# A change to a kernel

A Trainium2 kernel in raw Bass. Each change is traced through the code before it is run; then its result is given, and at the end why.

## The inputs

From the reference program:

~~~python
D_MODEL = 1024
BATCH = 1
SEQ = 256
DEPTH = 2
HEAD_DIM = 64
GDN_HEADS = 6
RET_HEADS = 4
MLSTM_HEADS = 6
GDN_WIDTH = GDN_HEADS * HEAD_DIM
RET_WIDTH = RET_HEADS * HEAD_DIM
MLSTM_WIDTH = MLSTM_HEADS * HEAD_DIM
D_MIX = GDN_WIDTH + RET_WIDTH + MLSTM_WIDTH
CONV_WIDTH = 4
CHUNK = 64
ROPE_BASE = 10000.0
N_GROUPS = 4
EXPERTS_PER_GROUP = 8
N_EXPERTS = N_GROUPS * EXPERTS_PER_GROUP
TOP_K = 2
D_EXPERT = D_MODEL // 4
EPS = 1e-6
IN_SPLITS = (3 * GDN_WIDTH, GDN_WIDTH, GDN_HEADS, GDN_HEADS,
             RET_WIDTH, RET_WIDTH, RET_WIDTH, RET_WIDTH,
             2 * MLSTM_WIDTH, MLSTM_WIDTH, MLSTM_WIDTH, MLSTM_HEADS, MLSTM_HEADS)
D_IN_PROJ = sum(IN_SPLITS)
kernel_name = 'hymba_style_gdn_retention_mlstm_hmoe'
_drawn_inputs = setup_inputs
def setup_inputs(seed: int = 0) -> dict:
    key = jax.random.key(seed)
    ks = jax.random.split(key, 24)
    f32 = jnp.float32
    L = DEPTH
    def normal(k, shape, scale):
        return scale * jax.random.normal(k, shape, f32)
    def gain(k, shape):
        return 1.0 + 0.02 * jax.random.normal(k, shape, f32)
    a_init = jax.random.uniform(ks[4], (L, GDN_HEADS), f32, 1.0, 16.0)
    dt = jnp.exp(jax.random.uniform(ks[5], (L, GDN_HEADS), f32, math.log(1e-3), math.log(1e-1)))
    dt_bias = dt + jnp.log(-jnp.expm1(-dt))
    f_bias = jnp.linspace(3.0, 6.0, MLSTM_HEADS, dtype=f32)[None, :] + normal(ks[10], (L, MLSTM_HEADS), 0.1)
    return {
        'x': normal(ks[0], (BATCH, SEQ, D_MODEL), 1.0),
        'norm_mix': gain(ks[1], (L, D_MODEL)),
        'w_in': normal(ks[2], (L, D_MODEL, D_IN_PROJ), D_MODEL ** -0.5),
        'gdn_conv': normal(ks[3], (L, CONV_WIDTH, 3 * GDN_WIDTH), CONV_WIDTH ** -0.5),
        'gdn_a_log': jnp.log(a_init),
        'gdn_dt_bias': dt_bias,
        'gdn_norm': gain(ks[6], (L, GDN_WIDTH)),
        'ret_norm': gain(ks[7], (L, RET_WIDTH)),
        'mlstm_conv': normal(ks[8], (L, CONV_WIDTH, 2 * MLSTM_WIDTH), CONV_WIDTH ** -0.5),
        'mlstm_i_bias': normal(ks[9], (L, MLSTM_HEADS), 0.1),
        'mlstm_f_bias': f_bias,
        'mlstm_norm': gain(ks[11], (L, MLSTM_WIDTH)),
        'w_out': normal(ks[12], (L, D_MIX, D_MODEL), D_MIX ** -0.5),
        'norm_ffn': gain(ks[13], (L, D_MODEL)),
        'router_group': normal(ks[14], (L, D_MODEL, N_GROUPS), D_MODEL ** -0.5),
        'router_expert': normal(ks[15], (L, D_MODEL, N_EXPERTS), D_MODEL ** -0.5),
        'router_bias': normal(ks[16], (L, N_EXPERTS), 0.01),
        'expert_gate': normal(ks[17], (L, N_EXPERTS, D_MODEL, D_EXPERT), D_MODEL ** -0.5),
        'expert_up': normal(ks[18], (L, N_EXPERTS, D_MODEL, D_EXPERT), D_MODEL ** -0.5),
        'expert_down': normal(ks[19], (L, N_EXPERTS, D_EXPERT, D_MODEL), D_EXPERT ** -0.5),
        'norm_final': gain(ks[20], (D_MODEL,)),
    }
def setup_inputs(seed=0):
    import zlib
    import numpy as np
    out = dict(_drawn_inputs(seed))
    spreads = {}
    factors = {'ret_norm': 4.353,
     'mlstm_i_bias': 64.0,
     'norm_final': 25.769,
     'gdn_norm': 8.326,
     'mlstm_norm': 3.984,
     'router_bias': 3.616,
     'norm_ffn': 2.793}
    for name, (base, spread) in spreads.items():
        noise = np.random.default_rng([zlib.crc32(name.encode()), seed]).standard_normal(out[name].shape)
        drawn = base * np.exp(spread * noise) if base else spread * noise
        out[name] = __import__('jax').numpy.asarray(drawn.astype(out[name].dtype))
    for name, factor in factors.items():
        out[name] = (out[name] * factor).astype(out[name].dtype)
    return out
~~~

## The kernel

This version passes the check below. Parts that the changes do not touch are left out, as marked.

~~~python
from contextlib import ExitStack
import math
import concourse.bass as bass
from concourse import mybir
F32 = mybir.dt.float32
BF16 = mybir.dt.bfloat16
U32 = mybir.dt.uint32
I32 = mybir.dt.int32
ALU = mybir.AluOpType
ACT = mybir.ActivationFunctionType
AX_X = mybir.AxisListType.X
P = 128
LAYERS = 2
D = 1024
T = 256
TT = T // P
KD = D // P
HD = 64
GH, RH, MH = 6, 4, 6
GP, RP, MP = GH // 2, RH // 2, MH // 2
MIX = GP + RP + MP
CONV = 4
GROUPS, PER_GROUP = 4, 8
EXPERTS = GROUPS * PER_GROUP
DE = D // 4
EPS = 1e-6
RING = 12
SPARE = 4
SLOT = 2048
COLS = SLOT // KD
QUADS = EXPERTS // 4
CAP = P // 4
MAXROUND = T // CAP
COUNT = T + CAP
NEG = -1e30
QK_SCALE = HD ** -0.5
GW, RW, MW = GH * HD, RH * HD, MH * HD
C_Z = 3 * GW
C_B = C_Z + GW
C_RQ = C_B + 2 * GH
C_RV = C_RQ + 2 * RW
C_RG = C_RV + RW
C_MQ = C_RG + RW
C_MV = C_MQ + 2 * MW
C_MO = C_MV + MW
C_I = C_MO + MW
D_IN = C_I + 2 * MH
NG = 2 * GH + 2 * MH
PROJ = [("gatesT", [(C_B, 2 * GH), (C_I, 2 * MH)])]
# ... lines 50 to 56 left out
GATE_TILES = [(0, 1), (2,), (3, 4), (5, 6), (7,)]
SLOT_OF = {name: i for i, (name, _) in enumerate(PROJ)}
WIDTH = {name: sum(n for _, n in cols) for name, cols in PROJ}
NPROJ = len(PROJ)
NMIX = NPROJ + D // COLS
NMOE = 3 * EXPERTS
WIDE = RING + SPARE
LAP = 4
assert NMIX == 2 * RING and LAP * 12 % WIDE == 0 and QUADS % LAP == 0 and D_IN == 4120
CONST = ["ident", "cum", "ncum", "nsuffix", "before", "ones", "nones", "headsum", "swap"]
LEVELS = [2 ** i for i in range(7)]
PAR = {}
# ... lines 69 to 72 left out
    _at += _n
NPAR = _at
NCONST = len(CONST) * P + T + 384 + 2 * T + COUNT + 8
LN_EXP = "natural_log_exp_and_others"
def psum_plan():
    order = [("hT", i) for i in range(4)] + ["gatesT", ("gdn", 0), "gates"] + [("gdn", s) for s in range(1, 5)]
    order += ["rows", "cols", ("gate", 0), ("gate", 1), ("beta", 0), ("beta", 1)] + [("nrm", s) for s in range(3)]
    order += [("vt", p) for p in range(GP)] + [("dec", 0)]
    for h in range(GH):
        if h == 2:
            order += [("gate", 2)]
        if h % 2 == 0 and h // 2 + 1 < GP:
            order += [("dec", h // 2 + 1)]
        order += [("kq0", h), ("kq1", h)]
    order += [("gate", 3)] + [("A", g) for g in range(3)] + [("gate", 4)] + [("X", 0, g) for g in range(3)]
    for lev in range(1, 7):
        order += [("W", lev, g) for g in range(3)] + [("Z", lev, g) for g in range(3)]
        if lev < 6:
            order += [("X", lev, g) for g in range(3)]
    order += ["u1", ("rqk", 0), "t1", "u2", ("rqk", 1)] + [("o", p) for p in range(GP)] + [("on", p) for p in range(GP)]
    order += [("rsw", 0), ("rsw", 1)] + [("mqk", s) for s in range(3)] + [("rv", 0), ("mv", 0)]
    order += [("rs", h) for h in range(RH)] + [("mdec", 0), ("mv", 1), ("o", 3), ("o", 4), ("mv", 2), ("on", 3), ("on", 4)]
    order += [("ms", 0), ("ms", 1), ("em", 0), ("mdec", 1), ("ms", 2), ("ms", 3), ("em", 1), ("em", 2)]
    banks = [i % 8 for i in range(len(order))]
    last = [("o", 5), ("mdec", 2), ("ms", 4), ("ms", 5), ("o", 6), ("on", 5), ("o", 7), ("on", 6), ("on", 7)]
    last += [("h2T", i) for i in range(4)] + ["logitsT", "logits", "rank"]
    banks += [n for n in range(D // COLS)] + [4 + i % 4 for i in range(len(last) - 1)] + [6]
    return list(zip(order + [("wo", n) for n in range(D // COLS)] + last, banks))
def trunk(nc, x_in, consts, level_masks, params, w_mix, router_w, e_gate, e_up, e_down, gain_final, out):
# ... lines 102 to 105 left out
    with ExitStack() as ctx:
        def sb(name, shape, dt=F32):
            return ctx.enter_context(nc.sbuf_tensor(name, shape, dt))
        def sem(name):
            return ctx.enter_context(nc.semaphore(name))
        ring = sb("ring", [P, RING, SLOT])
        x = sb("x", [P, TT, D])
        xn = sb("xn", [P, TT * D])
# ... lines 114 to 126 left out
        kq = sb("kq", [P, GH * 2 * 384])
# ... lines 128 to 130 left out
        rows = sb("rows", [P, T])
# ... lines 132 to 137 left out
        ss = sb("ss", [P, 8])
# ... lines 139 to 142 left out
        beta = sb("beta", [P, TT, GH])
# ... lines 144 to 160 left out
        def c(name):
            return cst[:, CONST.index(name), :]
        def pv(name, i=0, n=1):
            a, _ = PAR[name]
            return par[:, a + i:a + i + n]
        xn3 = xn[:, :].rearrange("p (t d) -> p t d", t=TT)
        hT3 = hT[:, :].rearrange("p (k t) -> p k t", k=KD)
        mixT = xn[:, :].rearrange("p (c t) -> p c t", c=MIX)
        raw3 = raw[:, :].rearrange("p (c t) -> p c t", c=9)
        Amat = raw[:, 0:12 * P].rearrange("p (m t) -> p m t", m=12)
        XT = xxt[:, 0:12 * P].rearrange("p (m t) -> p m t", m=12)
        X = xxt[:, 12 * P:24 * P].rearrange("p (m t) -> p m t", m=12)
        sqn = xxt[:, 0:6 * T].rearrange("p (c t) -> p c t", c=6)
        rn = xxt[:, 6 * T:12 * T].rearrange("p (c t) -> p c t", c=6)
        KQ = kq[:, :].rearrange("p (h a t) -> p h a t", h=GH, a=2)
        betab = kq[:, 5 * 768:6 * 768].rearrange("p (c t) -> p c t", c=3)
        HAL = T + 4
# ... lines 178 to 197 left out
        PwT = kq[:, 384:640]
        sg = kq[:, 640:896]
        hmid = kq[:, 896:1152]
        hmT = kq[:, 1152:1408].rearrange("p (f s) -> p f s", f=2)
        part = [kq[:, 1408 + 1024 * i:1408 + 1024 * (i + 1)].bitcast(BF16).rearrange("p (t d) -> p t d", t=TT) for i in range(3)]
        rest = hT[:, :].rearrange("p (t d) -> p t d", t=TT)
        gfin = kq[:, 0:D]
        fin = shared[:, 0:TT * D].rearrange("p (t d) -> p t d", t=TT)
        junk = xn[:, 0:D]
        ps = ctx.enter_context(nc.psum_tensor("ps", [P, 8, 512], F32))
        first = sem("layer_first")
        full = [sem(f"bank_full{b}") for b in range(8)]
        free = [sem(f"bank_free{b}") for b in range(8)]
# ... lines 211 to 247 left out
        gate_ready = sem("gate_ready")
# ... lines 249 to 262 left out
        acc_init = sem("acc_init")
        acc_last = sem("acc_last")
        x_out = sem("x_out")
        last = sem("layer_last")
        const_in = sem("const_in")
        sumsq = sem("sumsq")
        x_loaded = sem("x_loaded")
        init_done = sem("init_done")
        par_in = sem("par_in")
        rw_in = sem("rw_in")
        lvl_in = sem("lvl_in")
        par_ready = sem("par_ready")
        routed = sem("routed")
# ... lines 276 to 294 left out
        gfin_in = sem("gfin_in")
        out_ready = sem("out_ready")
        out_done = sem("out_done")
        per_layer = range(first.num, last.num + 1)
        def rounds_done(eng, rounds):
            return eng.snap(rounds, min_val=0, max_val=MAXROUND * QUADS * LAYERS)
        def end_of_layer(eng, l):
            eng.sem_inc(layer_end, 1)
            eng.wait_ge(layer_go, l + 1)
        block = ctx.enter_context(nc.Block())
        @block.sync
        def _(sync):
            sync.dma_start(x[:, :, :], x_in).then_inc(x_loaded, 16)
            sync.dma_start(shapes[:, :], consts).then_inc(const_in, 16)
            with sync.Fori(0, LAYERS) as l:
                start = l * (NMIX + SPARE + NMOE)
                for i in range(NMIX):
                    s = i % RING
                    n = WIDTH[PROJ[i][0]] if i < NPROJ else COLS
                    sync.wait_ge(slots_free, start + i + 1)
                    dst = ring[:, s, :].rearrange("p (k c) -> p k c", k=KD)
                    src = w_mix[l, i].rearrange("p (k c) -> p k c", k=KD)
                    if n == COLS:
                        dst, src = ring[:, s, :], w_mix[l, i]
                    else:
                        dst, src = dst[:, :, 0:n], src[:, :, 0:n]
                    sync.dma_start(dst, src).then_inc(arrived[s], 16)
                with sync.Fori(0, QUADS // LAP) as lap:
                    for u in range(LAP):
                        for m, src in enumerate((e_gate, e_up, e_down)):
                            for e in range(4):
                                i = 12 * u + 4 * m + e
                                sync.wait_ge(slots_free, start + NMIX + lap * (12 * LAP) + i + 1)
                                sync.dma_start(slot[i % WIDE], src[l, lap * (4 * LAP) + (4 * u + e)]).then_inc(arrived[i % WIDE], 16)
                sync.sem_inc(layer_end, 1)
            sync.wait_ge(out_ready, 1)
            sync.dma_start(out, fin).then_inc(out_done, 16)
            sync.wait_ge(out_done, 16)
        @block.gpsimd
        def _(pool):
            pool.dma_start(par_next[:, :], params[0]).then_inc(par_in, 16)
            pool.dma_start(rw[:, :, :], router_w[0]).then_inc(rw_in, 16)
            pool.dma_start(lvl[:, :, :], level_masks).then_inc(lvl_in, 16)
            pool.memset(epsc[:, :], EPS).then_inc(init_done, 1)
            pool.memset(lgT[:, :], 0.0).then_inc(init_done, 1)
            pool.memset(selin[:, :, :, :], 0.0).then_inc(init_done, 1)
            pool.memset(rows[:, :], 0.0).then_inc(init_done, 1)
            pool.memset(rt[:, :, :], -3e38).then_inc(init_done, 1)
            pool.memset(sel[:, :, :, :], -1.0).then_inc(init_done, 1)
            with pool.Fori(0, LAYERS) as l:
                pool.memset(kqz[:, :, :, :], 0.0).then_inc(kqz_zero, 1)
                pool.wait_ge(par_ready, l + 1)
                pool.sem_inc(first, 1)
                pool.dma_start(par_next[:, :], params[l + 1]).then_inc(par_in, 16)
                pool.wait_ge(lgT_ready, 2)
                pool.wait_ge(part_ready, 2)
                pool.tensor_tensor(rest, xn3[:, :, :], part[0], ALU.subtract).then_inc(rest_ready, 1)
                pool.wait_ge(part_ready, 3)
                pool.tensor_tensor(part[2], rest, part[1], ALU.subtract).then_inc(rest_ready, 1)
                pool.wait_ge(logits_read, l + 1)
                pool.sem_inc(first, 1)
                pool.dma_start(rw[:, :, :], router_w[l + 1]).then_inc(rw_in, 16)
                pool.wait_ge(layer_end, l * 4 + 4)
                pool.sem_inc(first, 1)
                pool.sem_clear(per_layer)
                pool.sem_inc(layer_go, 1)
            pool.dma_start(gfin, gain_final).then_inc(gfin_in, 16)
            pool.wait_ge(gfin_in, 16)
        @block.tensor
        def _(pe):
            rounds = pe.alloc_register("pe_rounds")
            pe.reg_mov(rounds, 0)
            nreg = pe.alloc_register("pe_nround")
            def begin(name):
                b, n = bank_of[name]
                if n:
                    pe.wait_ge(free[b], n)
                return ps[:, b, :]
            def done(ins, name):
                ins.then_inc(full[bank_of[name][0]], 1)
            def have_slot(start_lap, i):
                pe.wait_ge(arrived[i % RING], (start_lap + i // RING) * 16 + 16)
            def slot_w(i):
                return ring[:, i % RING, :].rearrange("p (k c) -> p k c", k=KD)
            held = []
            def release():
                if held:
                    b, n = bank_of[held.pop()]
                    pe.wait_ge(full[b], n + 1)
                    pe.sem_inc(slots_free, 1)
            def project_cm(name, start_lap):
                i = SLOT_OF[name]
                bank = begin(name)
                have_slot(start_lap, i)
                w = slot_w(i)
                for ct in range(WIDTH[name] // P):
                    for k in range(KD):
                        mm = pe.matmul(bank[:, ct * T:(ct + 1) * T], w[:, k, ct * P:(ct + 1) * P], hT3[:, k, :],
                                       start=(k == 0), stop=(k == KD - 1))
                done(mm, name)
                release()
                held.append(name)
# ... lines 397 to 409 left out
            def transpose_x(kind, xn_count):
                for i in range(4):
                    j, half = i // 2, i % 2
                    bank = begin((kind, i))
                    if half == 0:
                        pe.wait_ge(xn_ready, xn_count + j + 1)
                    for kk in range(4):
                        k = half * 4 + kk
                        mm = pe.transpose(bank[:, kk * P:(kk + 1) * P], xn3[:, j, k:D:KD], c("ident"))
                    done(mm, (kind, i))
            pe.sem_inc(slots_free, RING)
            pe.wait_ge(const_in, 16)
            pe.wait_ge(x_loaded, 16)
            with pe.Fori(0, LAYERS) as l:
                lap = l * (NMIX // RING + NMOE // WIDE)
                transpose_x("hT", 0)
                pe.wait_ge(init_done, 6)
                pe.wait_ge(hT_ready, 4)
                bank = begin("gatesT")
# ... lines 429 to 458 left out
                pe.matmul(bank[:, 0:12], c("cum"), dpos[:, 0, :], start=True, stop=True)
                pe.matmul(bank[:, 12:24], c("cum"), dpos[:, 1, :], start=True, stop=False)
                pe.matmul(bank[:, 18:24], c("ones"), dpos[:, 0, GH:GH + MH], start=False, stop=True)
                mm = pe.matmul(bank[:, 24:24 + GH], c("nsuffix"), dpos[:, 0, 0:GH], start=True, stop=True)
                done(mm, "cols")
                project_cm(("gate", 0), lap)
                project_cm(("gate", 1), lap)
                pe.wait_ge(rows_ready, 1)
                for p in range(GP):
                    if p % 2 == 0:
                        bank = begin(("beta", p // 2))
                    for a in range(2):
                        r = GH + 2 * p + a
# ... lines 472 to 474 left out
                        done(mm, ("beta", p // 2))
                for s in range(3):
                    bank = begin(("nrm", s))
                    pe.wait_ge(sq_ready, s + 1)
                    mm = pe.matmul(bank[:, :], c("headsum"), sqn[:, 2 * s:2 * s + 2, :], start=True, stop=True)
                    done(mm, ("nrm", s))
                def decay_rows(i):
                    bank = begin(("dec", i))
                    for a in range(2):
                        r = 2 * i + a
                        mm = pe.matmul(bank[:, a * T:(a + 1) * T], cst[:, 0, r:r + 1].to_broadcast([P, P]), rows[:, :],
                                       start=True, stop=True)
                    done(mm, ("dec", i))
                pe.wait_ge(raw_ready, 9)
                for p in range(GP):
                    bank = begin(("vt", p))
                    for j in range(TT):
                        mm = pe.transpose(bank[:, j * P:(j + 1) * P], raw3[:, 6 + p, j * P:(j + 1) * P], c("ident"))
                    done(mm, ("vt", p))
                decay_rows(0)
                for h in range(GH):
                    if h == 2:
                        project_cm(("gate", 2), lap)
                    if h % 2 == 0 and h // 2 + 1 < GP:
                        decay_rows(h // 2 + 1)
                    pe.wait_ge(kq_in_ready, h // 2 + 1)
                    bank = begin(("kq0", h))
                    done(pe.matmul(bank[:, :], kf[:, h // 2, 0:P], kqz[:, h, :, :], start=True, stop=True), ("kq0", h))
                    bank = begin(("kq1", h))
                    done(pe.matmul(bank[:, 0:T], kf[:, h // 2, P:T], kqz[:, h, :, P:T], start=True, stop=True), ("kq1", h))
                project_cm(("gate", 3), lap)
                for g in range(3):
                    bank = begin(("A", g))
                    pe.wait_ge(kq_ready, 2 * g + 2)
                    for m in range(4):
                        h, j = 2 * g + m // 2, m % 2
                        mm = pe.transpose(bank[:, m * P:(m + 1) * P], KQ[:, h, 0, 256 * j:256 * j + P], c("ident"))
# ... lines 512 to 565 left out
                def head_out(dst, value, weights):
                    pe.matmul(dst, value[0], weights[:, 0:T], start=True, stop=False)
                    return pe.matmul(dst[:, P:T], value[1], weights[:, T:384], start=False, stop=True)
# ... lines 569 to 576 left out
                def head_norm(cidx, src):
                    bank = begin(("on", cidx))
                    pe.wait_ge(o_sq_ready, cidx + 1)
                    done(pe.matmul(bank[:, 0:T], c("headsum"), src, start=True, stop=True), ("on", cidx))
# ... lines 581 to 595 left out
                def m_decay(p):
                    bank = begin(("mdec", p))
                    for a in range(2):
                        r = 32 + 2 * p + a
                        mm = pe.matmul(bank[:, a * T:(a + 1) * T], cst[:, 0, r:r + 1].to_broadcast([P, P]), rows[:, :],
                                       start=True, stop=True)
                    done(mm, ("mdec", p))
                def m_scores(p):
                    for h in (2 * p, 2 * p + 1):
                        bank = begin(("ms", h))
                        pe.matmul(bank[:, 0:T], kf[:, p, 0:P], kqz[:, h, 1, :], start=True, stop=True)
                        done(pe.matmul(bank[:, T:384], kf[:, p, P:T], kqz[:, h, 1, P:T], start=True, stop=True), ("ms", h))
                def m_floors(p):
                    bank = begin(("em", p))
                    for a in range(2):
                        r = 64 + 2 * p + a
                        mm = pe.matmul(bank[64 * a:64 * a + 64, 0:T], cst[:, 0, r:r + 1].to_broadcast([P, 64]), rows[:, :],
                                       start=True, stop=True)
                    done(mm, ("em", p))
                def m_out(p):
                    bank = begin(("o", 5 + p))
                    one = [cst[:, CONST.index("ones"), 0:64]] * 2
                    for a in range(2):
                        h = 2 * p + a
                        pe.wait_ge(p_ready, RH + h + 1)
                        v = [vm[:, j, h * HD:(h + 1) * HD] for j in range(TT)]
                        head_out(bank[64 * a:64 * a + 64, 0:T], v, mprob[:, h, :])
                        mm = head_out(bank[64 * a:64 * a + 64, T:2 * T], one, mprob[:, h, :])
                    done(mm, ("o", 5 + p))
# ... lines 625 to 647 left out
                def project_out(n, ks):
                    b = bank_of[("wo", n)][0]
                    w = slot_w(NPROJ + n)
                    for k in ks:
                        for j in range(TT):
                            mm = pe.matmul(ps[:, b, j * COLS:(j + 1) * COLS], mixT[:, k, j * P:(j + 1) * P], w[:, k, :],
                                           start=(k == 0 and j == 0), stop=(k == KD - 1 and j == TT - 1), skip_group_check=True)
                    return mm
                def begin_out(n):
                    begin(("wo", n))
                    have_slot(lap, NPROJ + n)
                    project_out(n, range(GP + RP))
# ... lines 660 to 726 left out
                def gather(n):
                    pe.wait_ge(psel_ready, n * 2 + 1)
                    for half in range(2):
                        for kk in range(4):
                            k = half * 4 + kk
                            for j in range(TT):
                                for i in range(3):
                                    mm = pe.matmul(ps[:, 4 + 3 * half, kk * P:(kk + 1) * P], part[i][:, j, k:D:KD], Psel[:, j, :],
                                                   start=(j == 0 and i == 0), stop=(j == TT - 1 and i == 2))
                        mm.then_inc(gath_full, 1)
# ... lines 737 to 746 left out
                        def group(m):
                            g = 3 * u + m
                            before = l * (NMOE // WIDE) if g % 4 == 3 else lap + NMIX // RING
                            return [4 * (g % 4) + e for e in range(4)], (before + mlap * (12 * LAP // WIDE) + g // 4) * 16 + 16
# ... lines 751 to 803 left out
        def _(act):
# ... lines 805 to 808 left out
            def link(ins):
                chain[0] += 1
                ins.then_inc(act_chain, 1)
                act.wait_ge(act_chain, chain[0])
            def get(name):
                b, n = bank_of[name]
                act.wait_ge(full[b], n + 1)
                return ps[:, b, :]
            def rstd(done_sem):
                link(act.activation(ss[:, 2:4], ss[:, 0:2], ACT.Ln, scale=1.0 / D, bias=epsc[:, :]))
                act.activation(ss[:, 4:6], ss[:, 2:4], ACT.Exp, scale=-0.5).then_inc(done_sem, 1)
            def conv_in(name, tiles, cin, i0):
                bank = get(name)
                for n_, _ in enumerate(tiles):
                    i = i0 + n_
                    if i >= 3:
                        act.wait_ge(cin_used, i - 2)
                    ins = act.activation(cin[:, i % 3, 3:3 + T], bank[:, n_ * T:(n_ + 1) * T], ACT.Copy)
                    link(ins)
                    act.sem_inc(cin_ready, 1)
                act.sem_inc(free[bank_of[name][0]], 1)
            def gates(s, f, scale=1.0):
                bank = get(("gate", s))
                tiles = GATE_TILES[s]
                link(act.activation(mixT[:, tiles[0]:tiles[-1] + 1, :],
                                    bank[:, 0:len(tiles) * T].rearrange("p (c t) -> p c t", t=T), f, scale=scale))
                act.sem_inc(gate_ready, 1)
                act.sem_inc(free[bank_of[("gate", s)][0]], 1)
            act.wait_ge(init_done, 1)
            act.wait_ge(x_loaded, 16)
            act.preload_act_table_set(LN_EXP)
            for j in range(TT):
                act.activation(junk, x[:, j, :], ACT.Square, accum_out=ss[:, j:j + 1]).then_inc(sumsq, 1)
                act.wait_ge(sumsq, j + 1)
            act.activation(ss[:, 2:4], ss[:, 0:2], ACT.Ln, scale=1.0 / D, bias=epsc[:, :]).then_inc(sumsq, 1)
            act.wait_ge(sumsq, 3)
            act.activation(ss[:, 4:6], ss[:, 2:4], ACT.Exp, scale=-0.5).then_inc(sumsq, 1)
            with act.Fori(0, LAYERS) as l:
                act.wait_ge(par_ready, l + 1)
# ... lines 848 to 852 left out
                act.wait_ge(gates_col, 1)
                act.activation(beta[:, :, :], sp[:, 0, :, 0:GH], ACT.Exp).then_inc(gates_e, 1)
                slots = [(0, 1), (2, 3), (4, 5), (6, 7), (8,)]
                for s, tiles in enumerate(slots):
                    conv_in(("gdn", s), tiles, cin_g, 2 * s)
                    if s:
                        for t in slots[s - 1]:
                            act.wait_ge(conv_ready, t + 1)
                            act.activation(raw3[:, t, :], acc_g[:, t % 4, :], ACT.Silu).then_inc(raw_ready, 1)
                act.wait_ge(conv_ready, 9)
                act.activation(raw3[:, 8, :], acc_g[:, 0, :], ACT.Silu).then_inc(raw_ready, 1)
                act.wait_ge(raw_ready, 9)
                for s in range(3):
                    act.activation(sqn[:, 2 * s:2 * s + 2, :], raw3[:, 2 * s:2 * s + 2, :], ACT.Square).then_inc(sq_ready, 1)
                act.wait_ge(const_in, 16)
                act.wait_ge(init_done, 6)
                gates(0, ACT.Silu)
                gates(1, ACT.Silu)
                act.preload_act_table_set(LN_EXP)
                for p in range(GP):
                    bank = get(("beta", p // 2))
                    ins = act.activation(betab[:, p, :], bank[:, (p % 2) * T:(p % 2) * T + T], ACT.Exp)
                    link(ins)
                    act.sem_inc(beta_ready, 1)
                    if p % 2 or p == GP - 1:
                        act.sem_inc(free[bank_of[("beta", p // 2)][0]], 1)
                for s in range(3):
                    bank = get(("nrm", s))
                    ins = act.activation(rn[:, 2 * s:2 * s + 2, :], bank[:, :], ACT.Ln, bias=epsc[:, :])
                    link(ins)
                    act.sem_inc(free[bank_of[("nrm", s)][0]], 1)
                    act.activation(rn[:, 2 * s:2 * s + 2, :], rn[:, 2 * s:2 * s + 2, :], ACT.Exp, scale=-0.5).then_inc(rn_ready, 1)
                for h in range(GH):
                    act.wait_ge(earg_ready, h + 1)
                    act.activation(ebuf[:, h % 2, :], ebuf[:, h % 2, :], ACT.Exp).then_inc(e_ready, 1)
                    if h == 3:
                        gates(2, ACT.Copy)
                act.wait_ge(kq_ready, GH)
                for g in range(3):
                    bank = get(("A", g))
                    link(act.activation(Amat[:, 4 * g:4 * g + 4, :], bank[:, :], ACT.Copy))
                    act.sem_inc(a_ready, 1)
                    act.sem_inc(free[bank_of[("A", g)][0]], 1)
                gates(3, ACT.Tanh, 0.5)
                gates(4, ACT.Tanh, 0.5)
                for lev in range(6):
                    for g in range(3):
                        bank = get(("X", lev, g))
                        link(act.activation(X[:, 4 * g:4 * g + 4, :], bank[:, :], ACT.Copy))
                        act.sem_inc(x_ready, 1)
                        act.sem_inc(free[bank_of[("X", lev, g)][0]], 1)
                    if lev == 0:
                        act.activation(mixT[:, 3:5, :], mixT[:, 3:5, :], ACT.Silu).then_inc(gate_ready, 1)
                act.preload_act_table_set(LN_EXP)
                for i, name in enumerate(("u1", "u2")):
                    bank = get(name)
                    link(act.activation(vb[:, i, :], bank[:, 0:GW], ACT.Copy))
                    act.sem_inc(u_ready, 1)
                    act.sem_inc(free[bank_of[name][0]], 1)
                def out_rr(cidx, dst):
                    bank = get(("on", cidx))
                    link(act.activation(dst, bank[:, 0:T], ACT.Ln, scale=1.0 / HD, bias=epsc[:, :]))
                    act.sem_inc(free[bank_of[("on", cidx)][0]], 1)
                    act.activation(dst, dst, ACT.Exp, scale=-0.5).then_inc(o_rr_ready, 1)
                for p in range(GP):
                    bank = get(("o", p))
# ... lines 919 to 926 left out
                for h in range(RH):
                    lgam = math.log(1.0 - 2.0 ** (-5.0 - h))
                    act.activation(rprob[h], dist[:, :], ACT.Exp, scale=lgam).then_inc(rdec_ready, 1)
                def mlstm_silu(t):
                    act.wait_ge(conv_ready, 9 + t + 1)
                    src = acc_m[:, t % 4, :]
                    if t < MP:
                        for a in range(2):
                            act.activation(kqz[64 * a:64 * a + 64, 2 * t + a, 1, :], src[64 * a:64 * a + 64, :],
                                           ACT.Silu).then_inc(mq_ready, 1)
                    else:
                        act.activation(kf[:, t - MP, :], src, ACT.Silu).then_inc(mq_ready, 2)
                act.wait_ge(conv_m_go, 1)
                for s in range(3):
# ... lines 941 to 947 left out
                def values(name, dst):
                    bank = get(name)
                    n = WIDTH[name]
                    link(act.activation(dst, bank[:, 0:TT * n].rearrange("p (j c) -> p j c", j=TT), ACT.Copy))
                    act.sem_inc(val_ready, 1)
                    act.sem_inc(free[bank_of[name][0]], 1)
                def m_weights(p):
                    for h in (2 * p, 2 * p + 1):
                        act.wait_ge(earg_ready, GH + h + 1)
                        act.activation(mprob[:, h, :], mprob[:, h, :], ACT.Exp).then_inc(e_ready, 1)
                def m_floor(p):
                    bank = get(("em", p))
                    link(act.activation(mem[:, p, :], bank[:, 0:T], ACT.Exp, scale=-1.0))
                    act.sem_inc(free[bank_of[("em", p)][0]], 1)
                def m_abs(p):
                    bank = get(("o", 5 + p))
                    act.activation(mden[:, p, :], bank[:, T:2 * T], ACT.Abs).then_inc(em_ready, 1)
                def m_square(p):
                    act.wait_ge(o_sq_in, p + 1)
                    act.activation(msq[:, p, :], mh[:, p, :], ACT.Square).then_inc(o_sq_ready, 1)
# ... lines 968 to 993 left out
                def x_square(j):
                    link(act.activation(junk, x[:, j, :], ACT.Square, accum_out=ss[:, j:j + 1]))
# ... lines 996 to 1041 left out
        def _(dve):
# ... lines 1043 to 1047 left out
            def link(ins):
                chain[0] += 1
                ins.then_inc(dve_chain, 1)
                dve.wait_ge(dve_chain, chain[0])
            def get(name):
                b, n = bank_of[name]
                dve.wait_ge(full[b], n + 1)
                return ps[:, b, :]
            def free_(name):
                dve.sem_inc(free[bank_of[name][0]], 1)
            def scale_x():
                for j in range(TT):
                    dve.tensor_scalar(xn3[:, j, :], x[:, j, :], ss[:, 4 + j:5 + j], None, ALU.mult).then_inc(xn_ready, 1)
            def evac_hT(kind, gain):
                for i in range(4):
                    j, half = i // 2, i % 2
                    bank = get((kind, i))
                    g = pv(gain, half * 4, 4).unsqueeze(2).to_broadcast([P, 4, P])
                    link(TTn(hT3[:, half * 4:half * 4 + 4, j * P:(j + 1) * P],
                             bank.rearrange("p (k t) -> p k t", k=4), g, ALU.mult))
                    dve.sem_inc(hT_ready, 1)
                    free_((kind, i))
# ... lines 1070 to 1077 left out
                        dve.wait_ge(mq_ready, 2 * (j_ - 3))
                link(dve.tensor_scalar(a, s[:, 0:T], w(0), None, ALU.mult))
                for t in range(1, CONV):
                    link(dve.scalar_tensor_tensor(out=a, in0=s[:, t:t + T], scalar=w(t), in1=a, op0=ALU.mult, op1=ALU.add))
                dve.sem_inc(conv_ready, 1)
                dve.sem_inc(cin_used, 1)
            dve.wait_ge(x_loaded, 16)
            with dve.Fori(0, LAYERS) as l:
                dve.wait_ge(par_in, l * 16 + 16)
                dve.sem_inc(first, 1)
                dve.wait_ge(sumsq, 4)
                scale_x()
                link(dve.tensor_copy(par[:, :], par_next[:, :]))
# ... lines 1091 to 1124 left out
                def wg(t):
                    return lambda k: pv("conv_g", t * CONV + k)
# ... lines 1127 to 1161 left out
                def earg(i, p):
                    bank = get(("dec", p))
                    h = i
                    bc = bank[:, (h % 2) * T:(h % 2 + 1) * T]
                    e = ebuf[:, h % 2, :]
                    for dst, src, col, lim in ((slice(0, P), slice(0, P), colv[:, h:h + 1], maskc[:, 0:P]),
                                               (slice(P, T), slice(P, T), colv[:, 24 + h:25 + h], maskc[:, P:T]),
                                               (slice(T, 384), slice(P, T), colv[:, 12 + h:13 + h], maskc[:, 0:P])):
                        link(dve.scalar_tensor_tensor(out=e[:, dst], in0=bc[:, src], scalar=col, in1=lim,
                                                      op0=ALU.add, op1=ALU.min))
                    dve.sem_inc(earg_ready, 1)
                def kq_mul(h):
                    dve.wait_ge(e_ready, h + 1)
                    e = ebuf[:, h % 2, :]
                    bank = get(("kq0", h))
                    link(TTn(KQ[:, h, :, 0:T], bank.rearrange("p (a t) -> p a t", a=2),
                             e[:, 0:T].unsqueeze(1).to_broadcast([P, 2, T]), ALU.mult))
                    free_(("kq0", h))
                    bank = get(("kq1", h))
                    link(TTn(KQ[:, h, :, T:384], bank[:, 0:T].rearrange("p (a t) -> p a t", a=2),
                             e[:, T:384].unsqueeze(1).to_broadcast([P, 2, P]), ALU.mult))
                    free_(("kq1", h))
                    dve.sem_inc(kq_ready, 1)
# ... lines 1185 to 1199 left out
                def diag(h):
                    return KQ[:, h, 0, :].rearrange("p (b t) -> p b t", b=3)[:, 0:3:2, :]
# ... lines 1202 to 1227 left out
                def head_result(cidx, src, rr):
                    dve.wait_ge(o_rr_ready, cidx + 1)
                    link(dve.scalar_tensor_tensor(out=rr, in0=src, scalar=pv("head_gain", cidx), in1=rr,
                                                  op0=ALU.mult, op1=ALU.mult))
                    link(TTn(mixT[:, cidx, :], rr, mixT[:, cidx, :], ALU.mult))
                    dve.sem_inc(mix_ready, 1)
# ... lines 1234 to 1259 left out
                def wm(t):
                    return lambda k: pv("conv_m", t * CONV + k)
                for t in range(6):
                    conv(9 + t, cin_m, acc_m, wm(t))
                for h in range(RH):
# ... lines 1265 to 1269 left out
                    free_(("rs", h))
                def m_exponents(p):
                    bank = get(("mdec", p))
                    for a in range(2):
                        h = 2 * p + a
                        bc = bank[:, a * T:(a + 1) * T]
                        link(dve.scalar_tensor_tensor(out=mprob[:, h, 0:T], in0=bc, scalar=colA[:, 0, h:h + 1],
                                                      in1=maskc[:, :], op0=ALU.add, op1=ALU.min))
                        link(dve.scalar_tensor_tensor(out=mprob[:, h, T:384], in0=bc[:, P:T], scalar=colA[:, 1, h:h + 1],
                                                      in1=maskc[:, 0:P], op0=ALU.add, op1=ALU.min))
                        dve.sem_inc(earg_ready, 1)
                    free_(("mdec", p))
                def m_multiply(p):
                    for h in (2 * p, 2 * p + 1):
                        bank = get(("ms", h))
                        dve.wait_ge(e_ready, GH + h + 1)
                        link(dve.scalar_tensor_tensor(out=mprob[:, h, :], in0=bank[:, 0:384], scalar=QK_SCALE,
                                                      in1=mprob[:, h, :], op0=ALU.mult, op1=ALU.mult))
                        dve.sem_inc(p_ready, 1)
                        free_(("ms", h))
                def m_divide(p):
                    bank = get(("o", 5 + p))
                    dve.wait_ge(em_ready, p + 1)
                    link(TTn(mden[:, p, :], mem[:, p, :], mden[:, p, :], ALU.max))
                    link(dve.reciprocal(mden[:, p, :], mden[:, p, :]))
                    link(TTn(mh[:, p, :], bank[:, 0:T], mden[:, p, :], ALU.mult))
                    dve.sem_inc(o_sq_in, 1)
                    free_(("o", 5 + p))
                m_exponents(0)
                for p in range(RP):
                    bank = get(("o", 3 + p))
                    head_result(3 + p, bank[:, 0:T], rrr[:, p, :])
                    free_(("o", 3 + p))
                m_multiply(0)
                m_exponents(1)
                m_multiply(1)
                m_exponents(2)
                m_divide(0)
                m_multiply(2)
                m_divide(1)
                head_result(5, mh[:, 0, :], mrr[:, 0, :])
# ... lines 1311 to 1358 left out
                def over(col):
                    return rt[:, :, col:col + 1].to_broadcast([P, TT, EXPERTS])
# ... lines 1361 to 1381 left out
                def select(q4, ids, n):
                    for j in range(TT):
                        rkq = sel[:, 0, j, q4].unsqueeze(2).to_broadcast([P, 4, CAP])
                        ins = TTn(Psel[:, j, :].rearrange("p (e s) -> p e s", e=4), ids.unsqueeze(1).to_broadcast([P, 4, CAP]),
                                  rkq, ALU.is_equal)
                    ins.then_inc(psel_ready, 1)
                    dve.wait_ge(psel_ready, n * 2 + 1)
                    for j in range(TT):
                        wq = sel[:, 1, j, q4].unsqueeze(2).to_broadcast([P, 4, CAP])
                        ins = TTn(Pwt[:, j, :].rearrange("p (e s) -> p e s", e=4),
                                  Psel[:, j, :].rearrange("p (e s) -> p e s", e=4), wq, ALU.mult)
                    ins.then_inc(psel_ready, 1)
                def selected(n):
                    for half in range(2):
                        dve.wait_ge(gath_full, n * 2 + half + 1)
                        TTn(hq[:, half * 4:half * 4 + 4, :], ps[:, 4 + 3 * half, :].rearrange("p (k s) -> p k s", k=4),
                            gq[:, half * 4:half * 4 + 4].unsqueeze(2).to_broadcast([P, 4, P]), ALU.mult).then_inc(hq_ready, 1)
# ... lines 1399 to 1426 left out
                dve.wait_ge(acc_last, 1)
                dve.tensor_copy(x[:, 0, :], ps[:, 0:2, :].rearrange("p b n -> p (b n)")).then_inc(x_out, 1)
                dve.wait_ge(squared, 1)
                dve.tensor_copy(x[:, 1, :], ps[:, 2:4, :].rearrange("p b n -> p (b n)")).then_inc(x_out, 1)
                dve.wait_ge(x_out, 2)
                end_of_layer(dve, l)
            chain[0] = 0
            dve.wait_ge(gfin_in, 16)
            for j in range(TT):
                link(dve.scalar_tensor_tensor(out=fin[:, j, :], in0=x[:, j, :], scalar=ss[:, 4 + j:5 + j], in1=gfin,
                                              op0=ALU.mult, op1=ALU.mult))
            dve.sem_inc(out_ready, 1)
def kernel(**inputs):
    import numpy as np
    import concourse.bacc as bacc
    from concourse.bass_utils import run_bass_kernel_spmd
    g = {k: np.ascontiguousarray(v) for k, v in inputs.items()}
    i = np.arange(P)
# ... lines 1445 to 1462 left out
    for s, (_, cols) in enumerate(PROJ):
# ... lines 1464 to 1470 left out
    def rows_all(a):
        return np.broadcast_to(a[:, None, :], (LAYERS, P, a.shape[1]))
    def conv_cols(a):
        return a.reshape(LAYERS, CONV, -1, P).transpose(0, 3, 2, 1).reshape(LAYERS, P, -1)
# ... lines 1475 to 1485 left out
    x_in = g["x"].reshape(TT, P, D).transpose(1, 0, 2)
    gain_final = np.broadcast_to(g["norm_final"][None, :], (P, D))
    nc = bacc.Bacc("TRN2", target_bir_lowering=False, num_devices=1)
    arrays, args = {}, []
    for name, a in [("x_in", x_in), ("consts", consts), ("level_masks", level_masks), ("params", params), ("w_mix", w_mix),
# ... lines 1491 to 1494 left out
        args.append(nc.dram_tensor(name, a.shape, F32, kind="ExternalInput").ap())
    out = nc.dram_tensor("out", (T, D), F32, kind="ExternalOutput").ap()
# ... lines 1497 to 1500 left out
~~~

## The check

Each version is built for the chip and then run in the instruction-level simulator with its race detector on. The run must end, and the outputs must be finite and agree with the reference within bounds. A version can fail by a data race, a semaphore race, a deadlock, NaN or inf, wrong values, a read of memory that it has not written, or a refusal by the build. The simulator fills memory that was never written with NaN and refuses most reads of bytes that still belong to an earlier tile.

## Change 1, to the kernel above

~~~diff
--- before.py
+++ after.py
@@ -76,15 +76,15 @@
 LN_EXP = "natural_log_exp_and_others"
 def psum_plan():
     order = [("hT", i) for i in range(4)] + ["gatesT", ("gdn", 0), "gates"] + [("gdn", s) for s in range(1, 5)]
-    order += ["rows", "cols", ("gate", 0), ("gate", 1), ("beta", 0), ("beta", 1)] + [("nrm", s) for s in range(3)]
+    order += ["rows", "cols", ("gate", 0), ("beta", 0), ("beta", 1)] + [("nrm", s) for s in range(3)] + [("gate", 1)]
     order += [("vt", p) for p in range(GP)] + [("dec", 0)]
     for h in range(GH):
-        if h == 2:
-            order += [("gate", 2)]
+        if h in (2, 4):
+            order += [("gate", h // 2 + 1)]
         if h % 2 == 0 and h // 2 + 1 < GP:
             order += [("dec", h // 2 + 1)]
         order += [("kq0", h), ("kq1", h)]
-    order += [("gate", 3)] + [("A", g) for g in range(3)] + [("gate", 4)] + [("X", 0, g) for g in range(3)]
+    order += [("A", g) for g in range(3)] + [("gate", 4)] + [("X", 0, g) for g in range(3)]
     for lev in range(1, 7):
         order += [("W", lev, g) for g in range(3)] + [("Z", lev, g) for g in range(3)]
         if lev < 6:
@@ -201,7 +201,7 @@
         hmT = kq[:, 1152:1408].rearrange("p (f s) -> p f s", f=2)
         part = [kq[:, 1408 + 1024 * i:1408 + 1024 * (i + 1)].bitcast(BF16).rearrange("p (t d) -> p t d", t=TT) for i in range(3)]
         rest = hT[:, :].rearrange("p (t d) -> p t d", t=TT)
-        gfin = kq[:, 0:D]
+        gfin = xn[:, D:2 * D]
         fin = shared[:, 0:TT * D].rearrange("p (t d) -> p t d", t=TT)
         junk = xn[:, 0:D]
         ps = ctx.enter_context(nc.psum_tensor("ps", [P, 8, 512], F32))
@@ -266,7 +266,7 @@
         last = sem("layer_last")
         const_in = sem("const_in")
         sumsq = sem("sumsq")
-        x_loaded = sem("x_loaded")
+        x_loaded = [sem(f"x_loaded{j}") for j in range(TT)]
         init_done = sem("init_done")
         par_in = sem("par_in")
         rw_in = sem("rw_in")
@@ -304,7 +304,8 @@
         block = ctx.enter_context(nc.Block())
         @block.sync
         def _(sync):
-            sync.dma_start(x[:, :, :], x_in).then_inc(x_loaded, 16)
+            for j in range(TT):
+                sync.dma_start(x[:, j, :], x_in[:, j, :]).then_inc(x_loaded[j], 16)
             sync.dma_start(shapes[:, :], consts).then_inc(const_in, 16)
             with sync.Fori(0, LAYERS) as l:
                 start = l * (NMIX + SPARE + NMOE)
@@ -327,9 +328,10 @@
                                 sync.wait_ge(slots_free, start + NMIX + lap * (12 * LAP) + i + 1)
                                 sync.dma_start(slot[i % WIDE], src[l, lap * (4 * LAP) + (4 * u + e)]).then_inc(arrived[i % WIDE], 16)
                 sync.sem_inc(layer_end, 1)
-            sync.wait_ge(out_ready, 1)
-            sync.dma_start(out, fin).then_inc(out_done, 16)
-            sync.wait_ge(out_done, 16)
+            for j in range(TT):
+                sync.wait_ge(out_ready, j + 1)
+                sync.dma_start(out[:, j, :], fin[:, j, :]).then_inc(out_done, 16)
+            sync.wait_ge(out_done, 16 * TT)
         @block.gpsimd
         def _(pool):
             pool.dma_start(par_next[:, :], params[0]).then_inc(par_in, 16)
@@ -351,6 +353,8 @@
                 pool.tensor_tensor(rest, xn3[:, :, :], part[0], ALU.subtract).then_inc(rest_ready, 1)
                 pool.wait_ge(part_ready, 3)
                 pool.tensor_tensor(part[2], rest, part[1], ALU.subtract).then_inc(rest_ready, 1)
+                with pool.If(l == LAYERS - 1):
+                    pool.dma_start(gfin, gain_final).then_inc(gfin_in, 16)
                 pool.wait_ge(logits_read, l + 1)
                 pool.sem_inc(first, 1)
                 pool.dma_start(rw[:, :, :], router_w[l + 1]).then_inc(rw_in, 16)
@@ -358,8 +362,6 @@
                 pool.sem_inc(first, 1)
                 pool.sem_clear(per_layer)
                 pool.sem_inc(layer_go, 1)
-            pool.dma_start(gfin, gain_final).then_inc(gfin_in, 16)
-            pool.wait_ge(gfin_in, 16)
         @block.tensor
         def _(pe):
             rounds = pe.alloc_register("pe_rounds")
@@ -419,7 +421,8 @@
                     done(mm, (kind, i))
             pe.sem_inc(slots_free, RING)
             pe.wait_ge(const_in, 16)
-            pe.wait_ge(x_loaded, 16)
+            for j in range(TT):
+                pe.wait_ge(x_loaded[j], 16)
             with pe.Fori(0, LAYERS) as l:
                 lap = l * (NMIX // RING + NMOE // WIDE)
                 transpose_x("hT", 0)
@@ -462,7 +465,6 @@
                 mm = pe.matmul(bank[:, 24:24 + GH], c("nsuffix"), dpos[:, 0, 0:GH], start=True, stop=True)
                 done(mm, "cols")
                 project_cm(("gate", 0), lap)
-                project_cm(("gate", 1), lap)
                 pe.wait_ge(rows_ready, 1)
                 for p in range(GP):
                     if p % 2 == 0:
@@ -478,6 +480,7 @@
                     pe.wait_ge(sq_ready, s + 1)
                     mm = pe.matmul(bank[:, :], c("headsum"), sqn[:, 2 * s:2 * s + 2, :], start=True, stop=True)
                     done(mm, ("nrm", s))
+                project_cm(("gate", 1), lap)
                 def decay_rows(i):
                     bank = begin(("dec", i))
                     for a in range(2):
@@ -493,8 +496,8 @@
                     done(mm, ("vt", p))
                 decay_rows(0)
                 for h in range(GH):
-                    if h == 2:
-                        project_cm(("gate", 2), lap)
+                    if h in (2, 4):
+                        project_cm(("gate", h // 2 + 1), lap)
                     if h % 2 == 0 and h // 2 + 1 < GP:
                         decay_rows(h // 2 + 1)
                     pe.wait_ge(kq_in_ready, h // 2 + 1)
@@ -502,7 +505,6 @@
                     done(pe.matmul(bank[:, :], kf[:, h // 2, 0:P], kqz[:, h, :, :], start=True, stop=True), ("kq0", h))
                     bank = begin(("kq1", h))
                     done(pe.matmul(bank[:, 0:T], kf[:, h // 2, P:T], kqz[:, h, :, P:T], start=True, stop=True), ("kq1", h))
-                project_cm(("gate", 3), lap)
                 for g in range(3):
                     bank = begin(("A", g))
                     pe.wait_ge(kq_ready, 2 * g + 2)
@@ -835,9 +837,9 @@
                 act.sem_inc(gate_ready, 1)
                 act.sem_inc(free[bank_of[("gate", s)][0]], 1)
             act.wait_ge(init_done, 1)
-            act.wait_ge(x_loaded, 16)
             act.preload_act_table_set(LN_EXP)
             for j in range(TT):
+                act.wait_ge(x_loaded[j], 16)
                 act.activation(junk, x[:, j, :], ACT.Square, accum_out=ss[:, j:j + 1]).then_inc(sumsq, 1)
                 act.wait_ge(sumsq, j + 1)
             act.activation(ss[:, 2:4], ss[:, 0:2], ACT.Ln, scale=1.0 / D, bias=epsc[:, :]).then_inc(sumsq, 1)
@@ -867,7 +869,6 @@
                 act.wait_ge(const_in, 16)
                 act.wait_ge(init_done, 6)
                 gates(0, ACT.Silu)
-                gates(1, ACT.Silu)
                 act.preload_act_table_set(LN_EXP)
                 for p in range(GP):
                     bank = get(("beta", p // 2))
@@ -882,18 +883,20 @@
                     link(ins)
                     act.sem_inc(free[bank_of[("nrm", s)][0]], 1)
                     act.activation(rn[:, 2 * s:2 * s + 2, :], rn[:, 2 * s:2 * s + 2, :], ACT.Exp, scale=-0.5).then_inc(rn_ready, 1)
+                gates(1, ACT.Copy)
                 for h in range(GH):
                     act.wait_ge(earg_ready, h + 1)
                     act.activation(ebuf[:, h % 2, :], ebuf[:, h % 2, :], ACT.Exp).then_inc(e_ready, 1)
                     if h == 3:
                         gates(2, ACT.Copy)
+                gates(3, ACT.Copy)
                 act.wait_ge(kq_ready, GH)
                 for g in range(3):
                     bank = get(("A", g))
                     link(act.activation(Amat[:, 4 * g:4 * g + 4, :], bank[:, :], ACT.Copy))
                     act.sem_inc(a_ready, 1)
                     act.sem_inc(free[bank_of[("A", g)][0]], 1)
-                gates(3, ACT.Tanh, 0.5)
+                link(act.activation(mixT[:, 5:7, :], mixT[:, 5:7, :], ACT.Tanh, scale=0.5))
                 gates(4, ACT.Tanh, 0.5)
                 for lev in range(6):
                     for g in range(3):
@@ -902,7 +905,7 @@
                         act.sem_inc(x_ready, 1)
                         act.sem_inc(free[bank_of[("X", lev, g)][0]], 1)
                     if lev == 0:
-                        act.activation(mixT[:, 3:5, :], mixT[:, 3:5, :], ACT.Silu).then_inc(gate_ready, 1)
+                        act.activation(mixT[:, 2:5, :], mixT[:, 2:5, :], ACT.Silu).then_inc(gate_ready, 1)
                 act.preload_act_table_set(LN_EXP)
                 for i, name in enumerate(("u1", "u2")):
                     bank = get(name)
@@ -1081,7 +1084,8 @@
                     link(dve.scalar_tensor_tensor(out=a, in0=s[:, t:t + T], scalar=w(t), in1=a, op0=ALU.mult, op1=ALU.add))
                 dve.sem_inc(conv_ready, 1)
                 dve.sem_inc(cin_used, 1)
-            dve.wait_ge(x_loaded, 16)
+            for j in range(TT):
+                dve.wait_ge(x_loaded[j], 16)
             with dve.Fori(0, LAYERS) as l:
                 dve.wait_ge(par_in, l * 16 + 16)
                 dve.sem_inc(first, 1)
@@ -1296,11 +1300,11 @@
                     dve.sem_inc(o_sq_in, 1)
                     free_(("o", 5 + p))
                 m_exponents(0)
+                m_multiply(0)
                 for p in range(RP):
                     bank = get(("o", 3 + p))
                     head_result(3 + p, bank[:, 0:T], rrr[:, p, :])
                     free_(("o", 3 + p))
-                m_multiply(0)
                 m_exponents(1)
                 m_multiply(1)
                 m_exponents(2)
@@ -1430,12 +1434,10 @@
                 dve.tensor_copy(x[:, 1, :], ps[:, 2:4, :].rearrange("p b n -> p (b n)")).then_inc(x_out, 1)
                 dve.wait_ge(x_out, 2)
                 end_of_layer(dve, l)
-            chain[0] = 0
             dve.wait_ge(gfin_in, 16)
             for j in range(TT):
-                link(dve.scalar_tensor_tensor(out=fin[:, j, :], in0=x[:, j, :], scalar=ss[:, 4 + j:5 + j], in1=gfin,
-                                              op0=ALU.mult, op1=ALU.mult))
-            dve.sem_inc(out_ready, 1)
+                dve.scalar_tensor_tensor(out=fin[:, j, :], in0=x[:, j, :], scalar=ss[:, 4 + j:5 + j], in1=gfin,
+                                         op0=ALU.mult, op1=ALU.mult).then_inc(out_ready, 1)
 def kernel(**inputs):
     import numpy as np
     import concourse.bacc as bacc
~~~

### Trace

1. The hunks, in the diff's order.
   - `psum_plan`: gate 1 moves behind the `nrm` banks, gate 3 moves before head 4.
   - `gfin` moves from `kq` to `xn[:, D:2 * D]`.
   - `x_loaded` becomes two semaphores, and the x load and output store are split per j.
   - The `gfin` load moves into the pool loop under `pool.If(l == LAYERS - 1)`; the later pool load and wait go.
   - PE: waits on both x semaphores, and moves the gate 1 and gate 3 projections.
   - ACT: per-j x waits, `gates(1)` and `gates(3)` moved and made Copy, an in-place Tanh on tiles 5:7, Silu on 2:5.
   - DVE: both x waits, `m_multiply(0)` ahead of two `head_result` calls, final loop without `link`.

2. Does PE order match the plan? New indices: rows 11, cols 12, gate0 13, beta 14-15, nrm 16-18, gate1 19, vt 20-22, dec0 23, dec1 24, kq h0 25-26, h1 27-28, gate2 29, dec2 30, h2 31-32, h3 33-34, gate3 35, h4 36-37, h5 38-39, A 40-42, gate4 43, X0 44-46. The PE code issues gate 0, beta, nrm, gate 1, vt, dec 0, then the loop with `h in (2, 4)`: h // 2 + 1 gives 2 and 3. The orders agree. A stays at 40, so every later bank is unchanged.

3. Can the new bank waits close a cycle? Use i needs use i-8 freed.
   - First trip: beta0 14 needs gates 6, beta1 15 needs gdn1 7, nrm 16-18 need gdn2-4 freed by `conv_in`. gate1 19 needs rows 11, which the old nrm2 at 19 also needed, and nothing new precedes its release.
   - Middle: vt1 21 needs gate0, freed by ACT before beta. dec0 23 needs beta1. kq0 of head 1 at 27 needs gate1. ACT frees that right after its nrm loop, waiting only on gate1's own full count.
   - Heads 4 and 5: gate3 35 needs kq0 of head 1, freed in `kq_mul(1)`. kq1 of head 4 at 37 needs gate2, freed by ACT after the Exp of h == 3. That Exp needs `earg_ready` 4, which involves only earlier heads, since `ebuf` has two slots.
   - kq0 of head 5 at 38 needs dec2, freed once the arguments for heads 4 and 5 are formed. Argument 5 reuses `ebuf` slot 1 after head 3, so it needs nothing of head 5.
   - Last: gate4 43 needs gate3, which ACT frees before waiting for `kq_ready`. X0 44-46 need head 4 and 5 banks freed by DVE. The wait graph stays acyclic.

4. Do the ring slots still go out in order? `project_cm` releases the previously held name. Gates 0, 1, 2, 3, 4 are still projected in that sequence with no other projection moved between them, so slot and `slots_free` counts agree. gate3 and gate4 now share bank 3. The release of gate3 waits its count after gate4 is issued, but gate4's `begin` already waited for ACT's free, which followed gate3's full. The slot is really finished.

5. Are the gate values right? Tiles are (0,1), (2), (3,4), (5,6), (7). Tile 2 is copied raw by `gates(1)`, tiles 3-4 by `gates(2)`, and `act.activation(mixT[:, 2:5, :], mixT[:, 2:5, :], ACT.Silu)` transforms all three once. Tiles 5-6 are copied, then `Tanh, scale=0.5` is applied in place, the old function. Each copy passes through `link`, so the in-place read waits for the write.

6. Can a consumer take a raw tile? `gate_ready` still reaches 6: copies at 2, 3 and 4, gate 4 at 5, Silu at 6. The Tanh is linked before `gates(4)`, hence complete before count 5. The count 4 no longer means tanh is done; the DVE wait on this semaphore is not printed, so no fault is asserted from it. For tile 2, `head_result` first waits `o_rr_ready`, raised by an ACT Exp issued well after the Silu. The Trainium skill's PSUM page calls the ScalarE queue strict FIFO; linked instructions between them also follow the Silu in that queue. Tile 2 is therefore behind it.

7. Does moving `m_multiply(0)` block? Counting from rs0 = a: rs3 a+3, mdec0 a+4, o3 a+6, o4 a+7, ms0 a+11, ms1 a+12, em0 a+13, mdec1 a+14. ms0 needs rs3; ms1 needs mdec0, freed at the end of `m_exponents(0)`. Neither needs o3 or o4. mdec1 does need o3, and DVE reaches `head_result(3)` before `m_exponents(1)`. `e_ready` 7 and 8 follow `earg_ready` from `m_exponents(0)`. The `mix_ready` order 3, 4, 5 is kept. ACT's call order here is not printed, but nothing printed before its weights needs the moved heads.

8. Is x safe? Each ACT Square waits its own `x_loaded[j]`; PE and DVE wait both. Each semaphore has one DMA and one threshold, 16. The new names lie after `last`, outside the range cleared per layer.

9. Is `xn[:, D:2D]` free when `gfin` lands? Its last readers are the split of xn and pool's `rest` subtraction. `lgT_ready` 2 follows the logits made from the evacuated h2T transposes. Pool's own earlier read matters, because the GPSIMD page of the Trainium skill says consecutive Pool instructions are no barrier. Here `pool.wait_ge(part_ready, 3)` comes after the part made from `rest`, so that read is complete; `part[2]` reads only `rest` and `part[1]`. Later `junk` writes only `xn[:, 0:D]`, and `mixT` is finished in that layer. No printed view reuses the upper half. `If` limits the load to l = 1, so no further `scale_x` overwrites it.

10. Does `gfin` reach its reader? `gfin_in` is declared after `last`, so the pool clear does not touch it. DVE waits 16 before reading. The pool wait that was removed had no other dependent. Whether the printed comparison is lowered as intended is builder behaviour; nothing printed contradicts it.

11. Is the output ordered? DVE raises `out_ready` per finished j; sync waits 1, then 2. Slices of `fin` are disjoint, and the two DMAs add 32, matching `16 * TT`; nothing waits at 16. `ss` and x are settled by `end_of_layer`. Without `link`, `chain[0] = 0` has no user left. The 3-D indexing of `out` fits a source of shape [P, TT, D].

12. Weighing: no cycle, stale tile or unordered access follows from the printed lines. The riskiest access is the early DMA into the upper half of `xn`; `pool.wait_ge(part_ready, 3)` with `lgT_ready` 2 closes it, and `junk` stays in the lower half. The residual risk is an unseen alias or gate wait. The forecast is a pass.

Verdict before the run: it passes the check (chance of passing: 80 in 100).

### Result

The version passed the check.

## Why change 1 passed

A near version deadlocked:

~~~text
DeadlockException: Deadlock detected!
simulate(): machine quiescent with 45 timeline(s) still parked — deadlock:
  core 0 I-1626: parked on SemWait { wait: SyncWait { sync_type: semaphore, id: 111, ant_name: Some("bank_free2"), wait_mode: sem_ge_imm, wait_value: Some(16), wait_reg: None }, receive_overhead_ns: 29 }
  core 0 I-3253: parked on SemWait { wait: SyncWait { sync_type: semaphore, id: 137, ant_name: Some("earg_ready"), wait_mode: sem_ge_imm, wait_value: Some(9), wait_reg: None }, receive_overhead_ns: 8 }
[cut]
~~~

From that version to this one:

~~~diff
--- before.py
+++ after.py
@@ -1302,9 +1302,9 @@
                 m_exponents(0)
                 m_multiply(0)
-                m_exponents(1)
                 for p in range(RP):
                     bank = get(("o", 3 + p))
                     head_result(3 + p, bank[:, 0:T], rrr[:, p, :])
                     free_(("o", 3 + p))
+                m_exponents(1)
                 m_multiply(1)
                 m_exponents(2)
~~~

The easiest place to break was the `m_multiply(0)` hunk, which reorders DVE work around bank 2. Counting the plan from `("hT", 0)` as 0, `("o", 3)` is entry 122 and `("mdec", 1)` entry 130. Both map to bank 2, so PE's `begin(("mdec", 1))` waits for `bank_free2` to reach 16. The increment that brings it there is `free_(("o", 3 + p))` with p = 0.

In this version the `head_result` loop stands before `m_exponents(1)`, so DVE frees entry 122 before it asks for entry 130. The multiply moved ahead needs neither: `("ms", 0)` at 127 follows `("rs", 3)` at 119, and `("ms", 1)` at 128 follows `("mdec", 0)` at 120, freed in `m_exponents(0)`.

The near version called `m_exponents(1)` before that loop. DVE then waits in `get(("mdec", 1))` for a bank that PE may not fill until DVE frees it. The message fits: I-1626 is parked on `bank_free2` at 16, and I-3253 on `earg_ready` at 9, which is ACT's wait `GH + h + 1` for h = 2. DVE's own wait is cut from the message, so its place in the cycle follows from the code. The rule comes from the code: in the round-robin part of the plan, entry i (from 8 on) reuses the bank of entry i-8 and waits for its release.

On a chip. No chip run of this version is shown, and a pass in the simulator leaves that open.

The trace in hindsight. The forecast was right. Step 7 decided it: "`mdec1` does need `o3`, and DVE reaches `head_result(3)` before `m_exponents(1)`" is exactly the order that the near version reverses. Its offsets recount with a = 116, and the indices of steps 2 and 3 recount as well.

Several closings rest on left-out lines: the DVE loop over heads in step 3, the producer of `part_ready` 3 in step 9, the shape of `out` in step 11, and ACT's call order, which step 7 admits. The pass settles, for the simulator, the doubts about the DVE wait on `gate_ready` (step 6), an alias of the upper half of `xn` (step 9) and the lowering of `pool.If` (step 10).

To carry over. When a consumer's calls are reordered over banks shared round robin, find for each awaited bank the earlier entry that it reuses, and, where the same engine releases that entry, check that it does so before it waits for the new one.
